# A change to a kernel

A Trainium2 kernel in raw Bass. Each change is traced through the code before it is run; then its result is given, and at the end why.

## The inputs

From the reference program:

~~~python
D_MODEL = 1024
BATCH = 1
SEQ = 512
DEPTH = 1
DEC_BATCH = 8
DEC_SEQ = 1
PAST_LEN = 4096
PAGE_SIZE = 128
N_META = 16
RWKV_WIDTH = D_MODEL // 2
RWKV_HEAD_DIM = 64
RWKV_HEADS = RWKV_WIDTH // RWKV_HEAD_DIM
DECAY_LORA = 64
AAA_LORA = 64
GATE_LORA = 128
SHIFT_WIDTH = 3 * RWKV_WIDTH + DECAY_LORA + AAA_LORA + GATE_LORA
LNX_EPS = 64e-5
RET_WIDTH = D_MODEL // 2
RET_HEADS = 4
RET_KEY_DIM = RET_WIDTH // RET_HEADS
RET_VAL_DIM = RET_WIDTH // RET_HEADS
RET_CHUNK = 128
ROPE_BASE = 10000.0
IN_WIDTH = SHIFT_WIDTH + 4 * RET_WIDTH + 2 * D_MODEL
N_GROUPS = 4
EXPERTS_PER_GROUP = 4
N_EXPERTS = N_GROUPS * EXPERTS_PER_GROUP
TOP_K = 2
EXPERT_FF = 256
RMS_EPS = 1e-6
kernel_name = "rwkv7_retention_hier_moe_step"
F32 = jnp.float32
_drawn_inputs = setup_inputs
def setup_inputs(seed: int = 0) -> dict:
    key = jax.random.key(seed)
    ks = jax.random.split(key, 40)
    n = lambda i, shape, s: jax.random.normal(ks[i], shape, F32) * s
    L = DEPTH
    return {
        'x_prompt': n(0, (BATCH, SEQ, D_MODEL), 1.0),
        'x_sample': n(1, (DEC_BATCH, DEC_SEQ, D_MODEL), 1.0),
        'state_wkv': n(2, (L, DEC_BATCH, RWKV_HEADS, RWKV_HEAD_DIM, RWKV_HEAD_DIM), 1.0),
        'state_shift': n(3, (L, DEC_BATCH, SHIFT_WIDTH), 1.0),
        'state_ret': n(4, (L, DEC_BATCH, RET_HEADS, RET_KEY_DIM, RET_VAL_DIM), 0.5),
        'meta_tokens': n(5, (N_META, D_MODEL), 1.0),
        'norm1_g': 1.0 + n(6, (L, D_MODEL), 0.05),
        'w_in': n(7, (L, D_MODEL, IN_WIDTH), D_MODEL ** -0.5),
        'shift_mu': jax.random.uniform(ks[8], (L, SHIFT_WIDTH), F32),
        'decay_w0': jax.random.uniform(ks[9], (L, RWKV_WIDTH), F32, -6.0, 1.0),
        'decay_up': n(10, (L, DECAY_LORA, RWKV_WIDTH), 0.1),
        'aaa_a0': n(11, (L, RWKV_WIDTH), 0.1),
        'aaa_up': n(12, (L, AAA_LORA, RWKV_WIDTH), 0.5 * AAA_LORA ** -0.5),
        'gate_up': n(13, (L, GATE_LORA, RWKV_WIDTH), GATE_LORA ** -0.5),
        'k_k': 0.85 + n(14, (L, RWKV_WIDTH), 0.05),
        'k_a': 1.0 + n(15, (L, RWKV_WIDTH), 0.05),
        'r_k': n(16, (L, RWKV_HEADS, RWKV_HEAD_DIM), 0.1),
        'lnx_w': 1.0 + n(17, (L, RWKV_WIDTH), 0.05),
        'lnx_b': n(18, (L, RWKV_WIDTH), 0.01),
        'w_branch_a': n(19, (L, RWKV_WIDTH, D_MODEL), RWKV_WIDTH ** -0.5),
        'w_branch_b': n(20, (L, RET_WIDTH, D_MODEL), RET_WIDTH ** -0.5),
        'w_out': n(21, (L, D_MODEL, D_MODEL), D_MODEL ** -0.5),
        'norm2_g': 1.0 + n(22, (L, D_MODEL), 0.05),
        'router_group_w': n(23, (L, D_MODEL, N_GROUPS), D_MODEL ** -0.5),
        'router_group_b': n(24, (L, N_GROUPS), 0.01),
        'router_expert_w': n(25, (L, D_MODEL, N_EXPERTS), D_MODEL ** -0.5),
        'router_expert_b': n(26, (L, N_EXPERTS), 0.01),
        'expert_w_gate': n(27, (L, N_EXPERTS, D_MODEL, EXPERT_FF), D_MODEL ** -0.5),
        'expert_w_up': n(28, (L, N_EXPERTS, D_MODEL, EXPERT_FF), D_MODEL ** -0.5),
        'expert_w_down': n(29, (L, N_EXPERTS, EXPERT_FF, D_MODEL), EXPERT_FF ** -0.5),
        'final_norm_g': 1.0 + n(30, (D_MODEL,), 0.05),
    }
def setup_inputs(seed=0):
    import zlib
    import numpy as np
    out = dict(_drawn_inputs(seed))
    spreads = {}
    factors = {'lnx_b': 5.41, 'router_group_b': 7.312, 'router_expert_b': 8.0}
    for name, (base, spread) in spreads.items():
        noise = np.random.default_rng([zlib.crc32(name.encode()), seed]).standard_normal(out[name].shape)
        drawn = base * np.exp(spread * noise) if base else spread * noise
        out[name] = jnp.asarray(drawn.astype(out[name].dtype))
    for name, factor in factors.items():
        out[name] = (out[name] * factor).astype(out[name].dtype)
    return out
~~~

## The kernel

This version passes the check below. Parts that the changes do not touch are left out, as marked.

~~~python
import math
from contextlib import ExitStack
import numpy as np
import concourse.bass as bass
from concourse import mybir
F32 = mybir.dt.float32
I32 = mybir.dt.int32
BF16 = mybir.dt.bfloat16
ALU = mybir.AluOpType
ACT = mybir.ActivationFunctionType
AX = mybir.AxisListType
P = 128
D = 1024
KD = D // P
META, SEQ, NB = 16, 512, 8
TP = META + SEQ
T = TP + NB
HT = T // 2
PAST = 4096
NP = 4
RH = 4
C = 64
CHUNKS = [(c * C, min(C, TP - c * C)) for c in range((TP + C - 1) // C)]
# ... lines 24 to 28 left out
NE, NG, EPG, FF = 16, 4, 4, 256
SLOTS = P
TT = (T + P - 1) // P
LASTT = T - (TT - 1) * P
# ... lines 33 to 45 left out
_n = 0
# ... lines 47 to 52 left out
_n = 0
# ... lines 54 to 110 left out
RS = [0, 2 * P, TP]
RB = []
# ... lines 113 to 121 left out
def order():
# ... lines 123 to 125 left out
    for h in range(1, RH):
        bigs += [(RET0 + k * RH + h, hf) for k in range(3) for hf in range(2)]
    bigs += [(RET0 + 12 + h, hf) for h in range(RH) for hf in range(2)]
    behind = [[] for _ in range(len(bigs) + 1)]
    for h in range(RH):
        b = 6 * h + 6
        ropes = [(h, 0), (RH + h, 0), (h, 1), (RH + h, 1)] if h == 0 else [(h, 0), (h, 1), (RH + h, 0), (RH + h, 1)]
        n = h * NB_H
        at_slot = {b + 1: [0], b + 2: [1], b + 3: [2, 3], b + 4: [4], b + 5: [5], b + 6: [6]}
        for i in range(b + 1, b + 8):
            behind[i] += [("att", n + k) for k in at_slot.get(i - 1, [])] + [("j_score", n + k) for k in at_slot.get(i, [])]
        behind[b] += [("j_vt", h), ("j_t4", h), ("rs_v", h)]
# ... lines 138 to 144 stand in the diff
    for h in range(RH - 1):
        behind[26 + 2 * h].append(("osq", h))
    s = [("sq", 0), ("sq", 1), ("j_norm", 0, 0), ("j_norm", 0, 1)]
    for i, (m, hf) in enumerate(bigs):
        s += [("j_proj", m, hf)] + behind[i]
    s += behind[len(bigs)]
# ... lines 151 to 153 left out
    put(0, 0, ("osq", RH - 1), ("phase2",))
    for h in range(RH):
        put(h // 2, h % 2 if h < 2 else h % 2, ("j_orms", h, 0), ("j_orms", h, 1))
    for h, n in enumerate((1, 2, 3, 6)):
# ... lines 158 to 281 left out
    for m in range(1, 8):
        s += [("j_out", m, 1)]
# ... lines 284 to 296 stand in the diff
WTILES = []
for _s in STEPS:
    if _s[0] in ("j_proj", "j_bb") and _s[2] == 0:
        WTILES.append((_s[0], _s[1], (0, 1)))
WIDX = {(k, m, h): n for n, (k, m, hs) in enumerate(WTILES) for h in hs}
NW = 3
def bank_of(step):
    return SLOT[step][0]
def hybrid_step(nc, I, O):
    with ExitStack() as ctx:
        E = ctx.enter_context
        sem_names = set()
        def sem(name):
            assert name not in sem_names
# ... lines 311 to 315 left out
        def at(n, *dims, start=None):
            if start is None:
                start = top[0]
                top[0] += n
            assert start + n <= NARENA, (start, n)
            a = arena[:, start:start + n]
            if len(dims) == 2:
                return a.rearrange("p (a b) -> p a b", a=dims[0])
            if len(dims) == 3:
                return a.rearrange("p (a b c) -> p a b c", a=dims[0], b=dims[1])
            if len(dims) == 4:
                return a.rearrange("p (a b c d) -> p a b c d", a=dims[0], b=dims[1], c=dims[2])
            return a
        con = at(NKEEP)
        vec = at(NVEC)
        vec_end = top[0]
# ... lines 332 to 337 left out
        wt = at(NW * 1024, NW, 8, P)
        ret_o = at(RH * T, RH, T)
        tmp = at(4 * T, 4, T)
# ... lines 341 to 348 stand in the diff
        s_new = at(RH * 1024, RH, NB, P)
# ... lines 350 to 356 stand in the diff
        k_f = at(NP * T, NP, T)
# ... lines 358 to 364 left out
        w_out = at(KD * KD * P, KD, KD, P, start=base)
# ... lines 366 to 369 left out
        raw0 = top[0]
# ... lines 371 to 387 left out
        w_ba = [at(2048, KD // 2, NP, P, start=x) for x in (base - 4 * T - RH * T, raw0)]
        ws = at(2048, NP, NB, 64)
        smp0 = top[0]
        t1 = at(512, NB, 64)
        t2 = at(512, NB, 64)
        wsmp = at(NP * NB, NP, NB)
        top[0] = max(top[0], raw0 + 4096 + 6144)
        mg0 = top[0]
# ... lines 396 to 399 left out
        lnx_eps = at(1)
# ... lines 401 to 406 stand in the diff
            if len(dims) == 2:
# ... lines 408 to 415 left out
        psum = E(nc.psum_tensor("psum", [P, 4096], F32))
        def bank(b, n=512, rows=P):
            return psum[0:rows, 512 * b:512 * b + n]
# ... lines 419 to 421 left out
        s_w = [sem(f"s_w{i}") for i in range(NW)]
        s_job = sem("s_job")
        s_free = {i: sem(f"s_free{i}") for i in (0, 1, 4, 5)}
        s_act = sem("s_act")
        s_dve = sem("s_dve")
# ... lines 427 to 434 left out
        s_kt4 = sem("s_kt4")
# ... lines 436 to 478 left out
        s_out = sem("s_out")
        s_rets = sem("s_rets")
        def job(step):
            return JOBS[step]
        def job_done(eng, step):
            eng.wait_ge(s_job, JOBS[step] + 1)
        def job_read(eng, step):
            b, n = SLOT[step]
            eng.wait_ge(s_free[b], n + 1)
        def job_ps(step, n=HT, rows=P):
            return bank(SLOT[step][0], n, rows)
# ... lines 490 to 504 left out
        def wk(c, s):
            t0, w = CHUNKS[c]
# ... lines 507 to 511 left out
        a0, a1, u_gone = base + KD * KD * P, base + KD * KD * P + 6144, vec_end + 6144
# ... lines 513 to 539 left out
        ff = at(2 * TT * NE, 2, TT, NE)
        wts = at(TT * NE, TT, NE)
        tq = at(2 * TT * NE, 2, TT, NE)
# ... lines 543 to 567 left out
        cnt = at(8)
        u2b = at(2 * D, 2, D)
        assert top[0] <= base, top[0] - base
        oneb = E(nc.sbuf_tensor("oneb", [P, P], BF16))
        trib = E(nc.sbuf_tensor("trib", [P, P], BF16))
        selb = E(nc.sbuf_tensor("selb", [P, TT, NE], BF16))
# ... lines 574 to 578 left out
        n_rounds = E(nc.sbuf_tensor("n_rounds", [P, 1], I32))
        ids = E(nc.sbuf_tensor("ids", [P, NPASS], I32))
# ... lines 581 to 586 stand in the diff
        s_wo = [sem(f"s_wo{i}") for i in range(2)]
        s_we = [sem(f"s_we{i}") for i in range(NWE)]
# ... lines 589 to 593 left out
        d_lg = sem("d_lg")
        d_x = sem("d_x")
        d_xc = sem("d_xc")
# ... lines 597 to 618 left out
        def route(dve, v, run, tt):
# ... lines 620 to 630 left out
            other = ll.unsqueeze(2).broadcast_to([P, NS, 4, 4])
# ... lines 632 to 634 left out
            tt(eq, eq, cc("tie", 4, 4).unsqueeze(1).broadcast_to([P, NS, 4, 4]))
            tt(gt, gt, eq, ALU.add)
            run(v.tensor_reduce(rank, gt, AX.X, ALU.add))
# ... lines 638 to 640 left out
            for i in range(2):
                fv = ff[:, i].rearrange("p t (g e) -> p (t g) e", g=NG)
                run(v.scalar_tensor_tensor(fv, rank[:, TT:NS, :], float(i), gax, ALU.is_equal, ALU.mult))
            tt(selb[:, :, :], ff[:, 0], ff[:, 1], ALU.add, s=d_sel)
            tt(tq, ff, cc("code").unsqueeze(1).unsqueeze(1).broadcast_to([P, 2, TT, NE]))
            run(v.tensor_reduce(first, tq, AX.X, ALU.add))
            tt(first, first, lost[:, :].unsqueeze(1).broadcast_to([P, 2, TT]), ALU.add)
            dve.wait_ge(d_pos, 1)
            tt(tq, ff, bank(7, NE * TT).rearrange("p (t e) -> p t e", t=TT).unsqueeze(1).broadcast_to([P, 2, TT, NE]))
            run(v.tensor_reduce(place, tq, AX.X, ALU.add))
            run(v.tensor_reduce(cnt[:, 0:1], bank(7)[:, NE * TT:NE * TT + NE], AX.X, ALU.max))
            tt(cnt[:, 1:ROUNDS], cnt[:, 0:1].broadcast_to([P, ROUNDS - 1]), cc("more"), ALU.is_gt)
            run(v.tensor_reduce(cnt[:, 6:7], cnt[:, 1:ROUNDS], AX.X, ALU.add))
            run(v.tensor_scalar(n_rounds[:, :], cnt[:, 6:7], 1.0, None, ALU.add), d_n)
        mixer = nc.Block()
        block = mixer.__enter__()
        @block.sync
        def _(sp):
# ... lines 659 to 669 left out
            def weights(i):
                kind, m, _ = WTILES[i]
                if i >= NW:
                    k0, m0, h0 = WTILES[i - NW]
                    job_done(sp, (k0, m0, h0[-1]))
                nk = KD if kind == "j_proj" else NP
                sp.dma_start(wt[:, i % NW, 0:nk, :], I["w_" + KINDS[kind]][m]).then_inc(s_w[i % NW], 16)
            for i in range(len(WTILES)):
                if i == 2:
                    tables()
                if i == NW:
                    sp.dma_start(s_new, I["rets0"]).then_inc(s_rets, 16)
                if i == 14 + NW:
# ... lines 683 to 692 stand in the diff
                weights(i)
                if i == WIDX[("j_bb", 7, 0)] + NW:
                    job_done(sp, ("j_bb", 7, 1))
# ... lines 696 to 699 left out
            sp.dma_start(O["wkvp"], st[:, NCH % 2]).then_inc(s_out, 16)
            sp.wait_ge(s_raw, SHIFT_TILES)
            sp.dma_start(O["shift"], sh).then_inc(s_out, 16)
            sp.wait_ge(s_ws, NP)
            sp.dma_start(O["wkvs"], ws).then_inc(s_out, 16)
            sp.wait_ge(s_ys, NP)
            for i in range(2):
                m = slice(4 * i, 4 * i + 4)
                sp.dma_start(w_out[:, m], I["w_out"][m].rearrange("m p k c -> p m k c")).then_inc(s_wo[i], 16)
                if i == 0:
                    for q in range(2):
                        job_done(sp, ("j_proj", GA0 + 7, q))
# ... lines 712 to 723 stand in the diff
            def u2_out(t):
                sp.wait_ge(d_u2, t + 1)
# ... lines 726 to 730 left out
            job_done(sp, ("j_out", KD - 1, 1))
# ... lines 732 to 735 left out
        def _(pe):
            mm = nc.tensor.matmul
            def open_job(step):
                b, n = SLOT[step]
                if n:
                    pe.wait_ge(s_free[b], n)
                return job_ps(step)
            def products(step, nk, rhs, part=None):
                kind, m, hf = step
                np_ = PARTS.get(kind)
                ps = job_ps(step) if part else open_job(step)
                i = WIDX[step]
                if hf == WTILES[i][2][0] and not part:
                    pe.wait_ge(s_w[i % NW], 16 * (i // NW + 1))
                for k in range(nk) if part is None else range(part * nk // np_, (part + 1) * nk // np_):
                    if step == ("j_proj", RET0, 0):
                        pe.wait_ge(s_u, k + 1)
                    if step == ("j_proj", RET0, 1):
# ... lines 754 to 759 stand in the diff
            for step in STEPS:
                kind = step[0]
                if kind == "j_norm":
                    ps = open_job(step)
                    for k in range(KD):
                        pe.wait_ge(s_sq if k % 2 == 0 else s_sqa, KD // 2 * step[2] + k // 2 + 1)
                        last = mm(ps, ones, merged[:, k, cols(step[2])], start=(k == 0), stop=(k == KD - 1))
                    last.then_inc(s_job, 1)
                elif kind == "j_proj":
                    products(step, KD, u, PARTS[kind] - 1 if step in halved else None)
                elif kind == "pre":
                    if step[1] == ("j_bb", 0, 0):
                        pe.wait_ge(s_on, RH)
                    _, whole_step, part = step
                    products(whole_step, *((KD, u) if whole_step[0] == "j_proj" else (NP, ret_o)), part)
                elif kind == "j_rope":
# ... lines 776 to 779 left out
                    ps = open_job(step)
                    mm(ps, perm, ret[:, j, cols(hf)], start=True, stop=True).then_inc(s_job, 1)
                elif kind in ("j_vt", "j_kt", "j_t4"):
                    h = step[1]
                    ps = open_job(step)
# ... lines 785 to 787 left out
                    else:
                        pe.wait_ge(s_kq, ROPES.index(("j_rope", RH + h, 1)) + 1)
# ... lines 790 to 798 left out
                    last.then_inc(s_job, 1)
# ... lines 800 to 809 left out
                elif kind == "rs_b":
                    h = step[1]
                    pe.wait_ge(s_sn, h + 1)
                    pe.wait_ge(s_kq, ROPES.index(("j_rope", h, 1)) + 1)
# ... lines 814 to 817 left out
                elif kind == "j_ros":
# ... lines 819 to 821 left out
                    mm(job_ps(step, NB), o_smp[0:32 + NB, h, :], fold[0:32 + NB], start=True,
                       stop=True).then_inc(s_job, 1)
                elif kind == "j_score":
                    h, r, j, i0, i1, first, last_ = RB[step[1]]
                    n = min(P, TP - j * P)
                    open_job(step)
                    pe.wait_ge(s_kq, ROPES.index(("j_rope", RH + h, 1)) + 1)
                    mm(job_ps(step, i1 - i0, n), ret[:, 4 + h, j * P:j * P + n], ret[:, h, i0:i1],
                       start=True, stop=True).then_inc(s_job, 1)
                elif kind == "att":
                    b = step[1]
                    h, r, j, i0, i1, first, last_ = RB[b]
# ... lines 834 to 836 left out
                        pe.wait_ge(s_atf[g % 2], g // 2)
# ... lines 838 to 856 stand in the diff
                    mm(ps, ones, tmp[:, step[1], cols(step[2])], start=True, stop=True).then_inc(s_job, 1)
                elif kind == "j_lora":
                    _, k, p, hf = step
                    ps = open_job(step)
                    pe.wait_ge(s_lin, 2)
                    rows = {"w": slice(0, 64), "a": slice(64, P), "g": slice(0, P)}[k]
                    w, x = (up_g, gd) if k == "g" else (up_wa, wad)
                    mm(ps, w[rows, p * P:(p + 1) * P], x[rows, cols(hf)], start=True, stop=True)\
                        .then_inc(s_job, 1)
                elif kind in ("j_kkn", "j_bon"):
                    _, p, hf = step
                    ps = open_job(step)
                    pe.wait_ge(s_kkt if kind == "j_kkn" else s_bont, p + 1)
                    mm(ps, bones, tmp[:, p, cols(hf)],
                       start=True, stop=True).then_inc(s_job, 1)
                elif kind == "j_bb":
                    products(step, NP, ret_o, PARTS[kind] - 1)
                elif kind == "wk_a":
                    c = step[1]
                    t0, w, _, _ = wk(c, 0)
# ... lines 877 to 1021 left out
                elif kind in ("j_sk", "j_sv", "j_sy"):
# ... lines 1023 to 1025 left out
                    mm(job_ps(step, 512), bones, (t2 if kind == "j_sv" else t1), start=True, stop=True)\
                        .then_inc(s_job, 1)
                elif kind == "j_mean":
# ... lines 1029 to 1033 left out
                    mm(un_ps(kind, n), bones, un(ly, n), start=True, stop=True).then_inc(s_job, 1)
                elif kind == "j_var":
                    g = step[1]
                    n0, n1, c0, c1 = VAR[g]
                    ps = open_job(step)
# ... lines 1039 to 1045 left out
                    last.then_inc(s_job, 1)
                elif kind == "j_bc":
# ... lines 1048 to 1057 left out
                    last.then_inc(s_job, 1)
                elif kind in ("j_ba", "j_out"):
                    _, m, hf = step
                    w, nk, x = (w_ba[m // 4][:, m % 4], NP, ly) if kind == "j_ba" else (w_out[:, m], KD, merged)
                    ps = open_job(step)
# ... lines 1063 to 1070 left out
                    last.then_inc(s_job, 1)
                elif kind == "tok":
# ... lines 1073 to 1075 left out
                    if k == 0 and g:
                        pe.wait_ge(d_xc, 2)
# ... lines 1078 to 1090 left out
                elif kind == "tok4":
                    for q in range(2):
                        job_read(pe, ("j_out", 6 + q, 1))
                    for k in range(KD):
                        last = nc.tensor.transpose(psum[0:LASTT, P * k:P * k + P], u[:, k, (TT - 1) * P:T], ident)
                    last.then_inc(d_x, 1)
                elif kind == "route":
                    pe.wait_ge(d_ltc, 2)
                    for t in range(TT):
                        n = rows_of(t)
# ... lines 1101 to 1106 stand in the diff
                        for q in range(min(t, TT - 1) + 1 if t < TT else TT):
# ... lines 1108 to 1113 stand in the diff
        @block.scalar
        def _(act):
            own = [0]
            def run(ins, s=None):
                if s is None:
                    own[0] += 1
                    ins.then_inc(s_act, 1)
                    act.wait_ge(s_act, own[0])
                else:
                    ins.then_inc(s, 1)
            def f(out, in_, fn=ACT.Copy, s=None, **kw):
                run(nc.scalar.activation(out, in_, fn, **kw), s)
            act.wait_ge(s_set, 2)
# ... lines 1127 to 1133 stand in the diff
                        f(merged[:, k, cols(step[1])], u[:, k, cols(step[1])], ACT.Square, s=s_sqa)
                if kind == "j_norm":
                    if step[2] == 0:
                        act.wait_ge(s_load, 32)
                    job_done(act, step)
                    f(tmp[:, 0, cols(step[2])], job_ps(step), ACT.Sqrt, scale=1.0 / D, bias=eps, s=free)
                elif kind == "j_proj":
                    _, m, hf = step
                    job_done(act, step)
                    if m < SHIFT_TILES:
# ... lines 1144 to 1148 left out
                        f(raw[:, i % 2, 1 + hf * HT:1 + (hf + 1) * HT], job_ps(step), s=free)
                        if hf:
                            job_read(act, ("j_proj", m, 0))
                            job_read(act, step)
                            f(sh[:, m, :], raw[:, i % 2, TP:TP + 9], s=s_raw)
                    elif m < RET0 + 12:
                        f(ret[:, m - RET0, cols(hf)], job_ps(step), s=free)
                    elif m < GA0:
                        f(ret[:, m - RET0, cols(hf)], job_ps(step), ACT.Sigmoid, s=s_sig)
                    elif m < GB0:
                        f(sga[:, m - GA0, cols(hf)], job_ps(step), ACT.Sigmoid, s=free)
                    else:
                        f(merged[:, m - GB0, cols(hf)], job_ps(step), ACT.Sigmoid, s=free)
# ... lines 1162 to 1173 stand in the diff
                    f(ret_o[:, step[1], TP:T], job_ps(step, NB), s=free)
                elif kind == "att":
                    b = step[1]
                    h, r, j, i0, i1, first, last_ = RB[b]
                    if last_:
# ... lines 1179 to 1187 stand in the diff
                    f(tmp[:, h, cols(hf)], job_ps(step), ACT.Sqrt, scale=1.0 / P, bias=eps, s=free)
                elif kind == "lora_in":
# ... lines 1190 to 1193 left out
                elif kind == "j_lora":
                    _, k, p, hf = step
                    job_done(act, step)
                    if k == "g":
                        f(g_f[:, p, cols(hf)], job_ps(step), s=free)
                    else:
                        f((ly if k == "w" else b_f)[:, p, cols(hf)], job_ps(step), ACT.Sigmoid,
                          bias=vv("w0" if k == "w" else "a0", p), s=free)
                elif kind == "j_kkn":
                    job_done(act, step)
                    f(tmp[:, step[1], cols(step[2])], job_ps(step), ACT.Sqrt, s=free)
                elif kind == "wk_e":
                    c = step[1]
                    t0, w, _, _ = wk(c, 0)
# ... lines 1208 to 1240 left out
                elif kind == "wk_s":
                    c = step[1]
                    t0, w, _, _ = wk(c, 0)
                    act.wait_ge(s_ps, 2 * c + 2)
                    f(ly[:, :, t0:t0 + w], bank(6, 256).rearrange("t (p k) -> t p k", p=NP)[:, :, 0:w], s=s_y)
                elif kind == "j_mean":
                    job_read(act, step)
                    f(un(tmp, step[1]), un(ly, step[1]), ACT.Square, s=s_vsd)
                elif kind == "j_var":
                    job_done(act, step)
                    n0, _, c0, c1 = VAR[step[1]]
                    if step[1] == 2:
                        f(un(tmp, n0), job_ps(step, NP * (c1 - c0)).rearrange("t (p k) -> t p k", p=NP), ACT.Sqrt,
                          scale=1.0 / 64, bias=lnx_eps, s=free)
# ... lines 1255 to 1261 stand in the diff
                    act.wait_ge(d_lt, 1)
                    act.wait_ge(d_ld, 48)
                    f(logt[:, cols(0)], bank(6, HT), s=d_ltc)
                    act.wait_ge(d_xc, 2)
# ... lines 1266 to 1272 left out
                elif kind == "route":
                    act.wait_ge(d_lt, 2)
                    f(logt[:, cols(1)], bank(7, HT), s=d_ltc)
                    src = [psum[:, 1024:2048], psum[:, 2048:3072], psum[0:LASTT, 0:1024]]
# ... lines 1277 to 1286 left out
                        f(u2_rows(t), src[t - 2], ACT.Copy, scale=rstd[0:n, t:t + 1], s=d_u2)
                    for t in range(2, TT):
# ... lines 1289 to 1295 stand in the diff
            own = [0]
            counts = {}
            def run(ins, s=None):
                s = s_dve if s is None else s
                counts[s.name] = counts.get(s.name, 0) + 1
                ins.then_inc(s, 1)
                if s.name in alone:
                    dve.wait_ge(s, counts[s.name])
# ... lines 1304 to 1306 left out
            def tt(out, a, b, op=ALU.mult, s=None):
                run(v.tensor_tensor(out, a, b, op), s)
            def stt(out, a, sc_, b, op0, op1, s=None):
                run(v.scalar_tensor_tensor(out, a, sc_, b, op0, op1), s)
            def ts(out, a, s1, s2, op0, op1=None, s=None):
                run(v.tensor_scalar(out, a, s1, s2, op0, op1) if op1 is not None
                    else v.tensor_scalar(out, a, s1, None, op0), s)
            run(v.memset(ones, 1.0), s_set)
            run(v.memset(eps, EPS), s_set)
            run(v.memset(lnx_eps, LNX_EPS))
# ... lines 1317 to 1323 stand in the diff
                        x = u[:, k, cols(step[1])]
                        tt(merged[:, k, cols(step[1])], x, x, s=s_sq)
                elif kind == "j_norm":
# ... lines 1327 to 1329 left out
                    job_read(dve, step)
# ... lines 1331 to 1334 left out
                elif kind == "j_proj":
# ... lines 1336 to 1345 left out
                    elif RET0 + 12 <= m < GA0:
                        nsig += 1
                        dve.wait_ge(s_sig, nsig)
                        tt(ret[:, m - RET0, cols(hf)], job_ps(step), ret[:, m - RET0, cols(hf)], s=free)
                elif kind == "j_rope":
                    _, j, hf = step
                    a = 1.0 if j < RH else P ** -0.5
                    dve.wait_ge(s_load2, 80)
                    x = ret[:, j, cols(hf)]
                    job_done(dve, step)
                    stt(tmp[:, 2, 0:HT], job_ps(step), a, cc("sin")[:, cols(hf)], ALU.mult, ALU.mult, s=free)
                    stt(tmp[:, 3, 0:HT], x, a, cc("cos")[:, cols(hf)], ALU.mult, ALU.mult)
                    job_read(dve, step)
                    tt(x, tmp[:, 2, 0:HT], tmp[:, 3, 0:HT], ALU.add, s=s_kq)
# ... lines 1360 to 1371 stand in the diff
                    if h == 0:
                        run(v.memset(o_smp[0:32 + NB], 0.0))
                        tt(fold[0:32 + NB], ident[0:32 + NB, 0:NB], ident[0:32 + NB, 32:32 + NB], ALU.add)
                        dve.wait_ge(s_rets, 16)
# ... lines 1376 to 1382 stand in the diff
                    dve.wait_ge(s_rsp, h + 1)
                    stt(s_new[:, h].rearrange("p b v -> p (b v)"), s_new[:, h].rearrange("p b v -> p (b v)"),
                        GAMMA[h], psum[:, 3072:4096], ALU.mult, ALU.add, s=s_sn)
                elif kind == "rs_b":
                    h = step[1]
                    dve.wait_ge(s_roq, h + 1)
                    for q in range(2):
                        r = slice(32 * q, 32 * q + NB)
                        tt(o_diag[r], bank(6 + q)[r].rearrange("p (b v) -> p b v", b=NB // 2),
                           bc(ident[r, 36 * q:36 * q + NB // 2], P))
                        run(v.tensor_reduce(o_smp[r, h, :], o_diag[r].rearrange("p b v -> p v b"), AX.X, ALU.add),
                            s_od if q else None)
                elif kind == "j_score":
                    n_ = step[1]
                    h, r, j, i0, i1, first, last_ = RB[n_]
                    n = min(P, TP - j * P)
                    job_done(dve, step)
                    if n_ >= 3:
                        dve.wait_ge(s_att, n_ - 2)
                    d = cc("dec", RH, TP, rows=n)[:, h, i0 - j * P:i1 - j * P]
                    tt(sc[0:n, n_ % 3, 0:i1 - i0], job_ps(step, i1 - i0, n), d, s=free)
                elif kind == "osq":
                    h = step[1]
                    job_read(dve, ("j_ros", h))
# ... lines 1407 to 1409 left out
                    for q in range(2):
# ... lines 1411 to 1417 stand in the diff
                    h = step[1]
                    job_read(dve, ("j_orms", h, 0))
                    job_read(dve, ("j_orms", h, 1))
                    run(v.reciprocal(tmp[:, h, :], tmp[:, h, :]))
                    tt(ret_o[:, h, :], ret_o[:, h, :], tmp[:, h, :], s=s_on)
                elif kind == "kk_in":
                    p = step[1]
                    ts(kk_f[:, p, :], k_f[:, p, :], vv("kk", p), None, ALU.mult)
                    tt(tmp[:, p, :], kk_f[:, p, :], kk_f[:, p, :], s=s_kkt)
                elif kind == "scan":
                    p = step[1]
                    for hf in range(2):
                        job_read(dve, ("j_lora", "w", p, hf))
                    run(v.tensor_tensor_scan(ly[:, p, 0:TP], cc("reset"), ly[:, p, 0:TP], 0.0, ALU.mult, ALU.add))
                elif kind == "j_kkn" and step[2]:
# ... lines 1433 to 1454 left out
                elif kind == "wk_p":
                    _, c, i = step
                    q = c % 2
                    t0, w, _, _ = wk(c, 0)
# ... lines 1459 to 1476 left out
                elif kind == "wk_a":
                    c = step[1]
                    t0, w, _, _ = wk(c, 0)
# ... lines 1480 to 1502 left out
                elif kind == "wk_t":
# ... lines 1504 to 1509 left out
                    ps = bank(5, 256).rearrange("t (a p k) -> t a p k", a=2, p=NP)
# ... lines 1511 to 1530 left out
                elif kind in ("sm_a", "j_sk", "sm_b", "j_sv", "sm_c", "sm_y", "j_sy", "sm_d"):
# ... lines 1532 to 1534 left out
                    w_, a1, a2 = ws[:, p], t1, t2
# ... lines 1536 to 1557 left out
                    else:
                        ps = job_ps(step, 512).rearrange("k (b v) -> k b v", b=NB)
# ... lines 1560 to 1673 left out
        z_out = [sem(f"z_out{i}") for i in range(2)]
# ... lines 1675 to 1694 left out
        with nc.Fori(0, rounds) as r:
            def at_least(eng, s, per, n):
                assert n > 0
                eng.wait_ge(s, r * per + n)
            with nc.Block() as block:
                @block.sync
                def _(sp):
                    sp.wait_ge(d_x, 3)
                    sp.wait_ge(d_lt, 2)
# ... lines 1704 to 1709 stand in the diff
                    for i in range(NWE, NE + 1):
                        if i < NE:
# ... lines 1712 to 1722 left out
                    for t in range(TT):
# ... lines 1724 to 1726 left out
                        sp.dma_start(O["y"][t * P:t * P + n, :], xf[0:n, t, :]).then_inc(z_out[t % 2], 16)
                    for j in range(LATE):
                        at_least(sp, z_late[j], 16, 16)
                    sp.nop(nofuse=True)
# ... lines 1731 to 1737 stand in the diff
                            load_expert(sp, i)
                @block.gpsimd
                def _(pool):
                    def then(s, per, n):
                        at_least(pool, s, per, n)
                        pool.nop(nofuse=True)
# ... lines 1744 to 1749 left out
                    then(q_id, 1, 1)
# ... lines 1751 to 1773 left out
                    then(z_in, 16 * LATE, 16 * LATE)
                    for t in range(TT):
                        then(z_x[t], 16, 16)
                    def back(j):
                        if j == LATE - 1:
                            then(z_half, 1, 1)
                        then(z_add[j], 1, 1)
                        e = FIRST_LATE + j
                        pool.indirect_dma_start(x2_dram, bass.IndirectOffsetOnAxis(ap=ids[:, e:e + 1], axis=0),
                                                late[:, j, :], None, bounds_check=T - 1,
                                                oob_is_err=False).then_inc(z_back, 16)
# ... lines 1785 to 1791 stand in the diff
                        pool.indirect_dma_start(O["y"], bass.IndirectOffsetOnAxis(ap=ids[:, e:e + 1], axis=0), fin[j], None,
                                                bounds_check=T - 1, oob_is_err=False).then_inc(z_late[j], 16)
                @block.tensor
                def _(pe):
# ... lines 1796 to 1803 left out
                    pe.wait_ge(d_xc, TT)
# ... lines 1805 to 1957 left out
                def _(dve):
                    v = nc.vector
                    def tt(out, x, y, op, s):
                        v.tensor_tensor(out, x, y, op).then_inc(s, 1)
# ... lines 1962 to 1966 left out
                    def run(ins):
                        steps[0] += 1
                        ins.then_inc(q_dv, 1)
                        at_least(dve, q_dv, NDV, steps[0])
# ... lines 1971 to 2037 left out
                    for i in range(NPASS - 1):
# ... lines 2039 to 2041 left out
                        if i == 0:
                            at_least(dve, q_wsp, 1, 1)
                            v.tensor_reduce(w_s, bank(5)[:, 3 * NPASS:6 * NPASS].rearrange("p (a n) -> p n a", a=3),
                                            AX.X, ALU.add).then_inc(q_ws, 1)
# ... lines 2046 to 2116 left out
~~~

## The check

Each version is built for the chip and then run in the instruction-level simulator with its race detector on. The run must end, and the outputs must be finite and agree with the reference within bounds. A version can fail by a data race, a semaphore race, a deadlock, NaN or inf, wrong values, a read of memory that it has not written, or a refusal by the build. The simulator fills memory that was never written with NaN and refuses most reads of bytes that still belong to an earlier tile. The race detector takes semaphore waits and drains, with what follows from them, as order. Queue order serves between TensorE's matmuls and transposes, except in the row-tile case below; on another engine it does not order a compute instruction's write after an earlier compute instruction's read, whatever the distance. It also counts as data races, when nothing orders them, two engines on one PSUM bank and 32-partition quadrant, reads included; two matmuls from different row tiles of one tiling mode into one bank and quadrant; and two Pool instructions in which different Q7 cores both read or both write the same 16 partitions, the cores being counted from each operand's start partition. A wait on an engine's compute instruction covers its earlier compute instructions. Most reads of SBUF or PSUM bytes last written under another tensor's name are refused, padding included.

## Change 1, to the kernel above

~~~diff
--- before.py
+++ after.py
@@ -138,7 +138,6 @@
         behind[b + 1] += [("j_kt", h)]
         behind[b + 2] += [("rs_a", h)]
         behind[b + 4] += [("rs_b", h)]
-        behind[b + 5] += [("j_rst", h)]
         behind[b + 6] += [("j_ros", h)]
         for i, (j, hf) in zip((4, 4, 5, 5) if h == 0 else range(b - 5, b - 1), ropes):
             behind[i].append(("j_rope", j, hf))
@@ -284,13 +283,14 @@
         if m >= 3:
             s += [("tok", 1, k) for k in (range(3) if m == 3 else [m - 1])]
     s += [("tok", 1, 7), ("tok4",), ("route",)]
+    s += [("j_rst", h) for h in range(RH)]
     return s
 STEPS = order()
 JOBS = {s: n for n, s in enumerate([s for s in STEPS if s[0].startswith("j_")])}
-SMALL = ("j_rope", "j_vt", "j_kt", "j_t4", "j_ros", "j_score", "j_rst", "j_orms", "j_lora", "j_kkn")
+SMALL = ("j_rope", "j_vt", "j_kt", "j_t4", "j_ros", "j_score", "j_orms", "j_lora", "j_kkn")
 SLOT = {}
 for _k, _b0 in ((False, 0), (True, 4)):
-    for _n, _s in enumerate([s for s in JOBS if (s[0] in SMALL) == _k]):
+    for _n, _s in enumerate([s for s in JOBS if (s[0] in SMALL) == _k and s[0] != "j_rst"]):
         SLOT[_s] = (_b0 + _n % 2, _n // 2)
 ROPES = [s for s in STEPS if s[0] == "j_rope"]
 KINDS = {"j_proj": "in", "j_bb": "bb"}
@@ -341,8 +341,7 @@
         base = top[0]
         con1 = at(NCON - NKEEP)
         ret = at(16 * T, 16, T)
-        v_tok = at(TT * 512, TT, RH, P)
-        k_tok = at(TT * 512, TT, RH, P)
+        kv = at(RH * 2 * TT * P, RH, 2, TT * P)
         k_smp = at(512, RH, P)
         sc = at(3 * (TP - RS[1]), 3, TP - RS[1])
         vb = at(1024, NB, P)
@@ -350,7 +349,6 @@
         o_smp = at(512, RH, P)
         o_diag = at(512, NB // 2, P)
         fold = at(NB)
-        ret_st = at(512, RH, P)
         top1 = top[0]
         top[0] = base
         r_f = at(NP * T, NP, T)
@@ -401,6 +399,10 @@
         dummy = at(1)
         shs = at(SHIFT_TILES * NB, SHIFT_TILES, NB, start=smp0)
         shd = at(SHIFT_TILES * NB, SHIFT_TILES, NB, start=smp0 + SHIFT_TILES * NB)
+        def k_tok(h, t0, t1, rows=P):
+            return kv[0:rows, h, 0, t0 * P:t1 * P].rearrange("p (t v) -> p t v", v=P)
+        def v_tok(h, t0, t1, rows=P):
+            return kv[0:rows, h, 1, t0 * P:t1 * P].rearrange("p (t v) -> p t v", v=P)
         def cc(name, *dims, rows=P):
             o, w = CON[name]
             a = con[0:rows, o:o + w] if o < NKEEP else con1[0:rows, o - NKEEP:o - NKEEP + w]
@@ -581,6 +583,12 @@
         eps2 = E(nc.sbuf_tensor("eps2", [P, 1], F32))
         fs = E(nc.sbuf_tensor("fs", [P, TT + LATE + 1], F32))
         rs = E(nc.sbuf_tensor("rs", [P, TT + LATE], F32))
+        kv_dram = nc.dram_tensor("kv_rows", [RH, P, 2, (TT - 1) * P], F32, kind="Internal").ap()
+        kvt_dram = nc.dram_tensor("kv_last", [RH, LASTT, 2, P], F32, kind="Internal").ap()
+        kv2 = [at(8 * P, 2, (TT - 1) * P, start=x) for x in (mg0 + KD * T, a1 + 6144, raw0 + 9216, vec_end)]
+        kvt2 = [at(2 * P, 2, P, start=x) for x in (mg0 + KD * T + 8 * P, a1 + 6144 + 8 * P, mg0 + KD * T + 10 * P, a1 + 6144 + 10 * P)]
+        assert mg0 + KD * T + 12 * P <= mg0 + 6144 and a1 + 6144 + 12 * P <= raw0 + 4096 and raw0 + 9216 + 8 * P <= mg0
+        ret_st = at(RH * P, RH, P, start=base - RH * P)
         u2_dram = nc.dram_tensor("u2_rows", [T, D], F32, kind="Internal").ap()
         x2_dram = nc.dram_tensor("x2_rows", [T, D], F32, kind="Internal").ap()
         s_ba = [sem(f"s_ba{i}") for i in range(2)]
@@ -683,10 +691,13 @@
                     sp.wait_ge(s_sn, RH)
                     sp.wait_ge(s_roq, RH)
                     sp.dma_start(O["rets"], s_new).then_inc(s_out, 16)
-                if i == 15 + NW:
-                    for h in range(RH):
-                        job_read(sp, ("j_rst", h))
-                    sp.dma_start(O["retp"], ret_st).then_inc(s_out, 16)
+                if i >= 8 and (i - 8) % 3 == 0 and (i - 8) // 3 < RH:
+                    h = (i - 8) // 3
+                    for k in ("j_vt", "j_kt", "j_t4"):
+                        job_read(sp, (k, h))
+                    sp.wait_ge(s_kt4, h + 1)
+                    sp.dma_start(kv_dram[h, :, :, :], kv[:, h, :, 0:(TT - 1) * P]).then_inc(s_out, 16)
+                    sp.dma_start(kvt_dram[h, :, :, :], kv[0:LASTT, h, :, (TT - 1) * P:TT * P]).then_inc(s_out, 16)
                 if i == 16 + 8:
                     sp.wait_ge(s_ph, 1)
                     sp.dma_start(ws, I["wkv0"]).then_inc(s_sld, 16)
@@ -712,12 +723,15 @@
                     sp.dma_start(u, I["x"]).then_inc(s_xr, 16)
                     for dst, src in ((wr[:, :, 0:20], I["w_r"]), (bias, I["b_r"])):
                         sp.dma_start(dst, src).then_inc(d_ld, 16)
-            sp.wait_ge(s_out, 16 * 5)
+            sp.wait_ge(s_out, 16 * (4 + 2 * RH))
             for hf in range(2):
                 job_read(sp, ("j_ba", 7, hf))
             sp.dma_start(g_row, I["gfrow"]).then_inc(d_ld, 16)
             for i in range(2):
                 load_expert(sp, i)
+            for h in range(RH):
+                sp.dma_start(kv2[h], kv_dram[h, :, :, :]).then_inc(s_rets, 16)
+                sp.dma_start(kvt2[h][0:LASTT], kvt_dram[h, :, :, :]).then_inc(s_rets, 16)
             def x2_out(t):
                 sp.wait_ge(d_xc, t + 1)
                 sp.dma_start(x2_dram[t * P:t * P + rows_of(t), :], x2t[0:rows_of(t), t, :]).then_inc(d_x2w, 16)
@@ -754,6 +768,12 @@
                         pe.wait_ge(s_u, KD + k + 1)
                     last = mm(ps, wt[:, i % NW, k, :], rhs[:, k, cols(hf)], start=(k == 0), stop=(k == nk - 1))
                 if part is None or part == np_ - 1:
+                    last.then_inc(s_job, 1)
+            def state(h, ps, j0, j1):
+                for j in range(j0, j1):
+                    k, v = [kvt2[h][0:LASTT, i, :] if j == TT - 1 else kv2[h][:, i, P * j:P * (j + 1)] for i in range(2)]
+                    last = mm(ps, k, v, start=(j == 0), stop=(j == TT - 1))
+                if j1 == TT:
                     last.then_inc(s_job, 1)
             pe.wait_ge(s_set, 1)
             halved = [s_[1] for s_ in STEPS if s_[0] == "pre"]
@@ -838,19 +858,9 @@
                     job_read(pe, ("j_score", b))
                     job_read(pe, ("j_vt", h))
                     job_read(pe, ("j_t4", h))
-                    x = mm(bank(2 + g % 2)[:, i0 - RS[r]:i1 - RS[r]], v_tok[0:n, j, h, :], sc[0:n, b % 3, 0:i1 - i0],
+                    x = mm(bank(2 + g % 2)[:, i0 - RS[r]:i1 - RS[r]], kv[0:n, h, 1, j * P:(j + 1) * P], sc[0:n, b % 3, 0:i1 - i0],
                            start=first, stop=last_)
                     x.then_inc(s_att, 1)
-                elif kind == "j_rst":
-                    h = step[1]
-                    open_job(step)
-                    job_read(pe, ("j_kt", h))
-                    pe.wait_ge(s_kt4, h + 1)
-                    for j in range(TT):
-                        n = LASTT if j == TT - 1 else P
-                        last = mm(job_ps(step, P), k_tok[0:n, j, h, :], v_tok[0:n, j, h, :], start=(j == 0),
-                                  stop=(j == TT - 1))
-                    last.then_inc(s_job, 1)
                 elif kind == "j_orms":
                     ps = open_job(step)
                     pe.wait_ge(s_osq, step[1] + 1)
@@ -1101,6 +1111,11 @@
                         last = mm(bank(6, 512, n)[:, 20 * t:20 * t + 20], logt[:, t * P:t * P + n], quad,
                                   start=True, stop=True)
                     last.then_inc(d_lg, 1)
+                    pe.wait_ge(s_rets, 16 * (1 + 2 * RH))
+                    for h in range(RH - 1):
+                        state(h, bank(6)[:, P * (h + 1):P * (h + 2)], 0, TT)
+                    pe.wait_ge(d_xc, 3)
+                    state(RH - 1, bank(2, P), 0, 2)
                     pe.wait_ge(d_sel, 1)
                     for t in range(TT + 1):
                         o = bank(7)[:, NE * t:NE * t + NE]
@@ -1108,6 +1123,7 @@
                             last = mm(o, trib[:, :] if q == t else oneb[:, :], selb[:, q, :], start=(q == 0),
                                       stop=(q == min(t, TT - 1)))
                     last.then_inc(d_pos, 1)
+                    state(RH - 1, bank(2, P), 2, TT)
         SHIFT_ORDER = [s_[1] for s_ in STEPS if s_[0] == "j_proj" and s_[1] < SHIFT_TILES and s_[2] == 0]
         def shifted(m):
             return [r_f, k_f, v_f][m // 4][:, m % 4, :] if m < 12 else (wad, gd)[m - 12]
@@ -1127,7 +1143,7 @@
             f(dummy, eps, ACT.Sqrt)
             for step in STEPS:
                 kind = step[0]
-                free = s_free[SLOT[step][0]] if step in JOBS else None
+                free = s_free[SLOT[step][0]] if step in SLOT else None
                 if kind == "sq":
                     for k in range(1, KD, 2):
                         act.wait_ge(s_x[step[1]][k // 2], 16)
@@ -1162,12 +1178,12 @@
                 elif kind == "j_vt":
                     h = step[1]
                     job_done(act, step)
-                    f(v_tok[:, 0:TT - 1, h, :], bank(bank_of(step)).rearrange("p (t v) -> p t v", t=TT - 1), s=free)
+                    f(v_tok(h, 0, TT - 1), bank(bank_of(step)).rearrange("p (t v) -> p t v", t=TT - 1), s=free)
                 elif kind == "j_t4":
                     h = step[1]
                     job_done(act, step)
                     ps = bank(bank_of(step), 2 * P, LASTT)
-                    f(v_tok[0:LASTT, TT - 1, h, :], ps[:, 0:P])
+                    f(kv[0:LASTT, h, 1, (TT - 1) * P:TT * P], ps[:, 0:P])
                     f(k_smp[0:LASTT, h, :], ps[:, P:2 * P], s=free)
                 elif kind == "j_ros":
                     job_done(act, step)
@@ -1179,9 +1195,6 @@
                         g = 2 * h + r
                         act.wait_ge(s_att, b + 1)
                         f(ret_o[:, h, RS[r]:RS[r + 1]], bank(2 + g % 2, RS[r + 1] - RS[r]), s=s_atf[g % 2])
-                elif kind == "j_rst":
-                    job_done(act, step)
-                    f(ret_st[:, step[1], :], job_ps(step, P), s=free)
                 elif kind == "j_orms":
                     _, h, hf = step
                     job_done(act, step)
@@ -1255,7 +1268,7 @@
                     else:
                         f(tmp[:, 0, c0:c1], job_ps(step, c1 - c0), ACT.Sqrt, scale=1.0 / 64, bias=lnx_eps, s=free)
                 elif kind == "x2":
-                    act.wait_ge(s_out, 16 * 5)
+                    act.wait_ge(s_out, 16 * (4 + 2 * RH))
                     act.wait_ge(d_x, 1)
                     for t in range(2):
                         f(x2t[:, t, :], psum[:, 1024 * (t + 1):1024 * (t + 2)], s=d_xc)
@@ -1289,7 +1302,11 @@
                         n = rows_of(t)
                         f(x2t[0:n, t, :], src[t - 2], s=d_xc)
                     act.wait_ge(d_ll, 1)
+                    job_done(act, ("j_rst", RH - 2))
+                    f(ret_st[:, 0:RH - 1, :], bank(6)[:, P:RH * P].rearrange("p (h v) -> p h v", v=P))
                     f(ex, ll, ACT.Exp, s=d_ex)
+                    job_done(act, ("j_rst", RH - 1))
+                    f(ret_st[:, RH - 1, :], bank(2, P))
         @block.vector
         def _(dve):
             v = nc.vector
@@ -1317,7 +1334,7 @@
             nsig = 0
             for step in STEPS:
                 kind = step[0]
-                free = s_free[SLOT[step][0]] if step in JOBS else None
+                free = s_free[SLOT[step][0]] if step in SLOT else None
                 if kind == "sq":
                     for k in range(0, KD, 2):
                         dve.wait_ge(s_x[step[1]][k // 2], 16)
@@ -1360,12 +1377,12 @@
                 elif kind == "j_kt":
                     h = step[1]
                     job_done(dve, step)
-                    tt(k_tok[:, 0:TT - 1, h, :], bank(bank_of(step)).rearrange("p (t v) -> p t v", t=TT - 1),
+                    tt(k_tok(h, 0, TT - 1), bank(bank_of(step)).rearrange("p (t v) -> p t v", t=TT - 1),
                        bc(cc("dend", TT, RH)[:, 0:TT - 1, h], P), s=free)
                 elif kind == "j_t4":
                     h = step[1]
                     job_read(dve, step)
-                    ts(k_tok[0:LASTT, TT - 1, h, :], k_smp[0:LASTT, h, :],
+                    ts(kv[0:LASTT, h, 0, (TT - 1) * P:TT * P], k_smp[0:LASTT, h, :],
                        cc("dend", TT, RH, rows=LASTT)[:, TT - 1, h:h + 1], None, ALU.mult, s=s_kt4)
                 elif kind == "rs_v":
                     h = step[1]
@@ -1376,7 +1393,7 @@
                     else:
                         dve.wait_ge(s_rsp, h)
                     job_read(dve, ("j_t4", h))
-                    tt(vb[0:LASTT], v_tok[0:LASTT, TT - 1, h, :].unsqueeze(1).broadcast_to([LASTT, NB, P]),
+                    tt(vb[0:LASTT], kv[0:LASTT, h, 1, (TT - 1) * P:TT * P].unsqueeze(1).broadcast_to([LASTT, NB, P]),
                        bc(cc("smask", rows=LASTT), P), s=s_vb)
                 elif kind == "rs_a":
                     h = step[1]
@@ -1411,7 +1428,7 @@
                         job_read(dve, ("j_proj", RET0 + 12 + h, q))
                     tt(ret_o[:, h, :], ret_o[:, h, :], ret[:, 12 + h, :])
                 elif kind == "phase2":
-                    dve.wait_ge(s_out, 32)
+                    dve.wait_ge(s_out, 16 * (1 + 2 * RH))
                     dve.wait_ge(s_att, len(RB))
                     run(v.memset(raw[:, :, 0:1], 0.0), s_ph)
                 elif kind == "orn":
@@ -1704,6 +1721,7 @@
                     for q in range(2):
                         at_least(sp, q_g[q], EVERY, 16)
                     load_expert(sp, 3)
+                    sp.dma_start(O["retp"], ret_st).then_inc(z_out[1], 16)
                     load_expert(sp, 4)
                     sp.wait_ge(d_x2w, 16 * TT)
                     load_expert(sp, 5)
@@ -1731,7 +1749,7 @@
                     at_least(sp, z_back, 16 * LATE, 16 * LATE)
                     sp.nop(nofuse=True)
                     at_least(sp, z_out[0], 48, 48)
-                    at_least(sp, z_out[1], 32, 32)
+                    at_least(sp, z_out[1], 48, 48)
                     sp.nop(nofuse=True)
                     with sp.If(r + 1 < rounds):
                         for i in range(3):
@@ -1785,7 +1803,7 @@
                     for j in range(LATE):
                         back(j)
                     then(z_out[0], 48, 48)
-                    then(z_out[1], 32, 32)
+                    then(z_out[1], 48, 48)
                     for j in range(LATE):
                         then(z_y, TT + LATE, TT + j + 1)
                         e = FIRST_LATE + j
~~~

### Trace

1. The hunks in order.
- `order()`: `("j_rst", h)` leaves `behind[b + 5]`, and four `j_rst` go after `("route",)`. `j_rst` leaves `SMALL` and `SLOT` but stays in `JOBS`.
- Arena: `v_tok` and `k_tok` become `kv` [P, 4, 2, 640]. `ret_st` moves to `base - 512`.
- New DRAM `kv_rows` and `kv_last`; new views `kv2`, `kvt2`.
- SP: the early `retp` store goes. Two stores per head go out on `s_out` at i = 8, 11, 14, 17. The `s_out` totals become 16*12, and 16*9 at `phase2`. Eight reloads come on `s_rets`.
- PE: `state()` is added, the old `j_rst` branch is removed, and `route` gains writes to banks 6 and 2.
- ACT and DVE: accessors change, `free` is taken from `SLOT`, and ACT copies banks 6 and 2 into `ret_st` after `d_ll`.
- Loop: the `retp` store is on `z_out[1]`, whose totals go from 32 to 48.

2. Job numbering. `JOBS` numbers `j_*` steps in STEPS order, so the four `j_rst` hold the last four numbers. PE reaches the `j_rst` steps themselves with no printed branch; the `s_job` increments come from `state`, when `j1 == TT`. Heads 0, 1, 2 increment inside `route` before `d_pos`, and head 3 after it. No other job increments in between, so `job_done(act, ("j_rst", RH - 2))` means three states complete. The numbering agrees.

3. Slots. Does dropping `j_rst` from `SLOT` leave a lookup behind? `free = s_free[SLOT[step][0]] if step in SLOT else None` avoids it. The remaining small jobs alternate between banks 4 and 5 and each is freed once by a reader. The removed `open_job` and `s_free` increment go together. Closed.

4. `kv` size: 4*2*5*128 = 5120 elements, against 2560 + 2560 before. With `ret_st` gone, phase 1 shrinks by 512. `k_tok(h, 0, 4)` is 128 x 4 x 128, the shape of its PSUM source. The tail writes take rows 0..LASTT-1, with T = 536 and LASTT = 24. The tail store reads `kv[0:LASTT, h, :, 512:640]`, both halves written by `j_t4` on ACT and DVE. Order is given by `job_read` of `j_t4` and `s_kt4 >= h + 1`. The main store waits for the readers of `j_vt` and `j_kt`. All bytes are written before they leave.

5. SP progress. At i = 8, h = 0 has b = 6; its `j_t4` stands at `behind[6]` and `j_kt` at `behind[7]`, about big tile 3, long before tile 8 is needed. At i = 14, h = 2 has b = 18, about tile 9. At i = 17, h = 3 has b = 24, about tile 12. PE has the weights for all of these, so no cycle appears.

6. `s_out`. By i = 17 there are 8 row stores plus `rets`, which is 9: `dve.wait_ge(s_out, 144)` at `phase2`. The stores of `wkvp`, `shift` and `wkvs` bring 12 = 4 + 2*4. Each wait asks for the whole sum issued up to that point. `wkvp` depends on work after `phase2`, so it cannot fill the earlier count. The reloads follow the wait for 192, so the DRAM rows have landed.

7. `s_rets`. The first load gives 16, used by `dve.wait_ge(s_rets, 16)`. The later eight give 144 = 16*(1+8), which is PE's wait. The new increments are issued after SP waited for `s_sn` and `s_out`, so the wait for 16 is already past. A full-sum wait is sound for DMAs sharing a semaphore.

8. Reload destinations. The assert bounds three of the ranges, and `kv2` heads 0 and 1 end where their tails begin (+8P). `kvt2[2]` at +10P also fits. `kv2[3]` at `vec_end` is old `wt` space, it seems, and its last reader is before `j_ba` 7. Which router buffers share these ranges is in left-out lines. The same holds for `ret_st` at the tail of `tmp` against `u2b`: the assert gives `top[0] <= base` only, and its slack is not printed.

9. Bank 2. `pe.wait_ge(d_xc, 3)` precedes `state(RH - 1, bank(2, P), 0, 2)`. ACT's copy of `src[0]` (banks 2 and 3) for t = 2 is the third `d_xc`, and the scaled copy into `u2_rows` stands before that loop, so the wait covers both reads. The group stays open while bank 7 receives other groups; the clearing of the written bits is per bank, so head 3's sum survives. ACT reads after its `job_done`. Closed.

10. Bank 6. The last logits matmuls write `bank(6, 512, n)[:, 20 * t:20 * t + 20]` for t = 0..4, columns 0..99, and `last.then_inc(d_lg, 1)` announces them. Next on PE comes `pe.wait_ge(s_rets, 16 * (1 + 2 * RH))`, then `state(h, bank(6)[:, P * (h + 1):P * (h + 2)], 0, TT)` for h = 0, 1, 2: columns 128..511 of the same bank, all four quadrants. Columns are disjoint, and clearing bits does not touch the logits data. Is the other engine's access ordered?

11. The logits can be read from bank 6 only after `d_lg`, by the router that forms `ll`; its exact read line is left out, but the logits have no other place. PE's state matmuls must therefore come after that read, or at least be ordered with it. The only wait between is on `s_rets`, incremented by SP loads issued after `s_out` and `j_ba` reads. Those loads know nothing of `d_lg` or `d_ll`. The next waits, `d_xc` 3 and `d_sel` 1, stand after the bank 6 states. ACT waits for `d_ll` before its own copy, but PE does not. So the logits read and fifteen matmuls into the same bank and quadrants are unordered. The Trainium skill's PSUM page says a TensorE write and another engine's read collide by bank and quadrant even at disjoint columns.

12. Remaining places. `retp` in the loop reads `ret_st`, whose last copies ACT waits for through `s_act` before leaving the block. `z_out[1]` gets t = 1, t = 3 and `retp`, 48; `z_out[0]` gets 0, 2, 4, also 48. Both totals match.

13. Weighing. The counts, row contents and state arithmetic hold. The unseen overlaps of step 8 stay open. The unordered pair on bank 6 exists on every schedule, since no semaphore path joins the logits read to PE's state writes. The forecast is a data race reported on PSUM bank 6 between the logits reader and the state matmuls.

Verdict before the run: it fails with a data race (chance of passing: 6 in 100).

### Result

The version failed with a data race.

~~~text
PsumBankConflict: PSUM bank conflict (core 0): DVE READ(psum) and the earlier PE WRITE(psum) both use PSUM bank 6, partitions 0-31, and nothing orders them: the earlier instruction is PE instruction #4008 and engine DVE is only synchronized with PE instructions through #3993.
Prior Instruction I-5232 :  PE Matmult out=[dt.float32@psum_set+3456:[[4096, 128], [1, 128]]] in=[dt.float32@arena_set+48581:[[51840, 24], [1, 128]], dt.float32@arena_set+48453:[[51840, 24], [1, 128]]] start_tensor_calc=False stop_tensor_calc=True tile_size=(32, 128) tile_position=(0, 0)  update:S[s_job]++1
Current Instruction I-7581 : DVE TensorScalarPtr wait:S[d_lg]>=1 out=[dt.float32@arena_set+9749:[[51840, 128], [1, 20]]] in=[dt.float32@psum_set+3072:[[4096, 128], [1, 20]], dt.float32@arena_set+10779:[[51840, 128], [1, 1]], dt.float32@arena_set+9729:[[51840, 128], [1, 20]]] op0=AluOpType.mult reverse0=False op1=AluOpType.add reverse1=False apply_transpose=False is_tensor_scalar_addr=False is_scalar_tensor_tensor=True is_tensor_tensor_scan=False negate_second_output=False  update:S[s_dve]++1
~~~

## Trying a fix

Steps 10 and 11 found this fault. The message's DVE `TensorScalarPtr`, released by `d_lg` >= 1, reads columns 0 to 19 at `psum_set+3072`; the PE matmul at 3456 is head 2's `state`, bank 6 column 384. PE must wait for `d_ll`. The patch also puts ACT's last `ret_st` copy on `d_xc`, ahead of the loop's `retp` store and PE writes, though step 12 already found that ACT waits for it through `s_act` before leaving the block.

~~~diff
--- before.py
+++ after.py
@@ -1113,4 +1113,5 @@
                     last.then_inc(d_lg, 1)
                     pe.wait_ge(s_rets, 16 * (1 + 2 * RH))
+                    pe.wait_ge(d_ll, 1)
                     for h in range(RH - 1):
                         state(h, bank(6)[:, P * (h + 1):P * (h + 2)], 0, TT)
@@ -1125,4 +1126,5 @@
                     last.then_inc(d_pos, 1)
                     state(RH - 1, bank(2, P), 2, TT)
+                    pe.wait_ge(d_xc, TT + 1)
         SHIFT_ORDER = [s_[1] for s_ in STEPS if s_[0] == "j_proj" and s_[1] < SHIFT_TILES and s_[2] == 0]
         def shifted(m):
@@ -1307,5 +1309,5 @@
                     f(ex, ll, ACT.Exp, s=d_ex)
                     job_done(act, ("j_rst", RH - 1))
-                    f(ret_st[:, RH - 1, :], bank(2, P))
+                    f(ret_st[:, RH - 1, :], bank(2, P), s=d_xc)
         @block.vector
         def _(dve):
@@ -1722,4 +1724,5 @@
                         at_least(sp, q_g[q], EVERY, 16)
                     load_expert(sp, 3)
+                    sp.wait_ge(d_xc, TT + 1)
                     sp.dma_start(O["retp"], ret_st).then_inc(z_out[1], 16)
                     load_expert(sp, 4)
~~~

ACT already takes `d_ll` >= 1 as the sign that `ll` is whole, so the same wait should place every logits read before `state` writes bank 6. PE waits for the later `d_sel` anyway, so no cycle appears. `d_xc` gains a sixth increment, after the five that its waits count, and no semaphore is added. The remaining risk is an overlap of `kv2`, `kvt2` or `ret_st` in left-out lines, or an unprinted use of `d_xc`. Chance of passing: 73 in 100.

The patched version passed the check.

The run confirms that `pe.wait_ge(d_ll, 1)` closes the reported conflict; the patched version was not run on a chip. It cures the fault and gives up the overlap of the states with DVE's logits work. That `d_ll` covers every logits read, and that `ret_st` lacked order, were guesses at left-out lines. The `d_xc` hunks were not tested alone, are unproven, and may order more than needed: PE now also waits for ACT's last copy.

## Why change 1 failed

The deciding rule comes from the message and from the Trainium skill's PSUM page: two engines on one bank and quadrant need order, even at disjoint columns. That page reports error 1004 and wrong reads, so a run on a chip can end in that error with wrong values when the two overlap (not run).

In the original kernel PE wrote nothing to bank 6 between the logits and `pe.wait_ge(d_sel, 1)`, which follows DVE's routing reads.

The trace in hindsight. The forecast was right. Steps 10 and 11 decided it. Step 11 inferred the logits read from left-out lines; the message now shows it. Step 8's "is old `wt` space" was a guess, and a wrong one: `up_wa` and `up_g` stand at `vec_end`, in the left-out allocations between it and `wt`. The patched version keeps those placements, so they, `ret_st` against `u2b`, and the semaphore totals of steps 6, 7 and 12 hold under this check. The patched version does not use step 12's order for `ret_st` through `s_act`: it puts the last copy on `d_xc` and makes SP wait for it.

To carry over. When matmuls are moved into spare columns of a PSUM bank that already holds a result, check that the first new matmul is ordered, by a direct wait or by a chain of waits, after every other engine's read of that bank in the 32-partition quadrants that the new matmuls write. A later wait on PE, or the new result's own reader waiting, does not order them.
